# A change to a kernel

A Trainium2 kernel in raw Bass. Each change is traced through the code before it is run; then its result is given, and at the end why.

## The inputs

From the reference program:

~~~python
D_MODEL = 1024
BATCH = 1
SEQ = 256
DEPTH = 2
PLE_DIM = 256
N_HEADS = 16
HEAD_DIM = 64
ATT_DIM = N_HEADS * HEAD_DIM
NSA_KV_HEADS = 4
NSA_KV_DIM = NSA_KV_HEADS * HEAD_DIM
CMP_BLOCK = 32
CMP_STRIDE = 16
CMP_HIDDEN = 256
SEL_BLOCK = 64
SEL_TOPN = 16
WINDOW = 512
NSA_Q_BLOCK = 64
NSA_PROJ = ATT_DIM + 6 * NSA_KV_DIM + 3 * N_HEADS
MOBA_KV_HEADS = 4
MOBA_KV_DIM = MOBA_KV_HEADS * HEAD_DIM
MOBA_BLOCK = 256
MOBA_TOPK = 3
MOBA_Q_BLOCK = 16
N_GROUPS = 4
EXPERTS_PER_GROUP = 8
N_EXPERTS = N_GROUPS * EXPERTS_PER_GROUP
TOPK_IN_GROUP = 2
D_EXPERT = 128
NORM_EPS = 1e-6
FORCED_SCORE = 1e9
DEPTH_2 = 4
N_MIXERS = 3
N_SUB = 3
D_FF = 2816
MACARON_W = 0.5
N_A = (DEPTH_2 + 2) // 3
N_B = (DEPTH_2 + 1) // 3
N_C = DEPTH_2 // 3
N_A_VRES = max(N_A - 1, 0)
RW_HEAD = 64
RW_HEADS = D_MODEL // RW_HEAD
RW_DECAY_LORA = max(32, int(round(1.8 * D_MODEL ** 0.5 / 32)) * 32)
RW_AAA_LORA = max(32, int(round(1.8 * D_MODEL ** 0.5 / 32)) * 32)
RW_GN_EPS = 64e-5
MB_GROUPS = 8
def setup_inputs(seed=0):
    out = dict(first_inputs(seed))
    for name, value in second_inputs(seed + 1).items():
        if name != "x":
            out[name + "_2"] = value
    return out
def setup_inputs(seed=0):
    import zlib
    import numpy as np
    out = dict(_drawn_inputs(seed))
    spreads = {}
    factors = {'a_ck_pos': 3.877,
     'k_norm_shared': 2.956,
     'b_q_norm': 2.739,
     'moe_b_expert': 2.916,
     'rw_w1_2': 8.0,
     'rw_w2_2': 8.0,
     'rw_a0_2': 8.0,
     'rw_k_k_2': 4.356,
     'rw_k_a_2': 4.149,
     'rw_ln_w_2': 7.653,
     'rw_ln_b_2': 8.0,
     'rw_v0_2': 8.0,
     'rw_v1_2': 3.424,
     'rw_v2_2': 3.397,
     'mb_conv_b_2': 8.0,
     'mb_D_2': 5.038,
     'mb_norm_g_2': 5.744,
     'sw_q_norm_2': 8.0,
     'sw_k_norm_2': 8.0,
     'sw_sinks_2': 200.0}
    for name, (base, spread) in spreads.items():
        noise = np.random.default_rng([zlib.crc32(name.encode()), seed]).standard_normal(out[name].shape)
        drawn = base * np.exp(spread * noise) if base else spread * noise
        out[name] = jnp.asarray(drawn.astype(out[name].dtype))
    for name, factor in factors.items():
        out[name] = (out[name] * factor).astype(out[name].dtype)
    return out
~~~

## The kernel

This version passes the check below. Parts that the changes do not touch are left out, as marked.

~~~python
from contextlib import ExitStack
import itertools
import numpy as np
import concourse.bass as bass
import concourse.mybir as mybir
from concourse.alu_op_type import AluOpType as ALU
F32 = mybir.dt.float32
FR = mybir.dt.float32r
I32 = mybir.dt.int32
ACT = mybir.ActivationFunctionType
AX = mybir.AxisListType
T = 256
D = 1024
KD = 8
SLOT = 3072
NSLOT = 4
PIECE = 1024
NPIECE = 8
# ... lines 19 to 77 left out
class Layout:
# ... lines 79 to 86 left out
    def chunk(self, rows, cols, fn):
        at = self.size
        self.chunks.append((at, rows, cols, fn))
        self.size += rows * cols
        return at
# ... lines 92 to 150 left out
    def up(self, *events, by=1):
        self.count += by
        for event in events:
            self.value[event] = self.count
        return self.sem, by
# ... lines 156 to 161 left out
    def then_inc(self, sem, by):
        return self
class Engine:
    def __init__(self, real, identity):
        self.real, self.identity, self.seen = real, identity, {}
    def wait_ge(self, sem, value):
        if self.real is not None and value > self.seen.get(sem.name, 0):
            self.real.wait_ge(sem, value)
            self.seen[sem.name] = value
    def tt(self, out, a, b, op):
        return self.real.tensor_tensor(out, a, b, op) if self.real else Uncounted()
    def ts(self, out, a, s1, s2, op0, op1=None):
        if not self.real:
            return Uncounted()
        if op1 is None:
            return self.real.tensor_scalar(out, a, s1, None, op0)
        return self.real.tensor_scalar(out, a, s1, s2, op0, op1)
    def stt(self, out, a, s, b, op0, op1):
        if not self.real:
            return Uncounted()
        return self.real.scalar_tensor_tensor(out=out, in0=a, scalar=s, in1=b, op0=op0, op1=op1)
# ... lines 183 to 197 left out
    def act(self, out, a, func, bias=0.0, scale=1.0, accum=None):
        if not self.real:
            return Uncounted()
        return self.real.activation(out, a, func, bias=bias, scale=scale, accum_out=accum)
    def mm(self, out, l, r, start, stop, skip=False):
        if not self.real:
            return Uncounted()
        return self.real.matmul(out, l, r, start=start, stop=stop, skip_group_check=skip)
# ... lines 206 to 215 left out
        self.at, self.off, self.rows, self.cols, self.dst, self.freed = at, off, rows, cols, dst, []
class Piece:
    def __init__(self, at, raw, hi, lo, chunk, by, old, after):
        self.at, self.raw, self.hi, self.lo, self.chunk = at, raw, hi, lo, chunk
        self.by, self.old, self.after = by, old, after
# ... lines 221 to 227 left out
        self.ms, self.pieces, self.due = ms, pieces, due
class Lin:
    def __init__(self, st, name, kt, groups):
        self.st, self.name, self.kt, self.groups = st, name, kt, groups
# ... lines 232 to 236 left out
def build_program(nc, stop=None):
    consts, ccol = shape_constants()
    L = Layout()
    pcol = plan_params(L)
    ctx = ExitStack()
    NC = consts.shape[1]
    def sb(name, cols, dt=F32, rows=128):
        return ctx.enter_context(nc.sbuf_tensor(name, [rows, cols], dt))
    signals = []
    def signal(name):
        signals.append(Signal(ctx.enter_context(nc.semaphore(name))))
        return signals[-1]
    product, scored, turned, summed, small = (signal(n) for n in ("product", "scored", "turned", "summed", "small"))
    w_hi, x_hi, a_out, a_step = (signal(n) for n in ("w_hi", "x_hi", "a_out", "a_step"))
    w_lo_v, x_lo, v_out, x_new, v_ada, v_step = (
# ... lines 252 to 256 left out
    hT = sb("hT", 2048)
    sq = sb("sq", 2048)
    vfirst = sb("vfirst", 2048)
    prm = sb("prm", L.cols)
# ... lines 261 to 264 left out
    rsb = sb("rsb", 256)
# ... lines 266 to 271 left out
    both_rows, both_cw = sb("both_rows", 32, FR), sb("both_cw", 256, FR)
# ... lines 273 to 275 left out
    with ExitStack() as other:
        def sc(name, cols, dt):
            return other.enter_context(nc.sbuf_tensor(name, [128, cols], dt))
# ... lines 279 to 283 left out
    with ExitStack() as other:
        other.enter_context(nc.sbuf_tensor("below_hz", [128, 4096], F32))
# ... lines 286 to 288 left out
    def v3(t, c0, n, w):
        return t[:, c0:c0 + n * w].rearrange("p (n w) -> p n w", w=w)
# ... lines 291 to 293 left out
    def pc(name, i=0, n=1, rows=128):
        return prm[0:rows, pcol[name] + i:pcol[name] + i + n]
    ident = C("ident")
    X3, H3, Q3 = (v3(t, 0, 8, T) for t in (xT, hT, sq))
    Hh, Hl = v3(hx, 0, 8, T), v3(hx, 2048, 8, T)
# ... lines 299 to 329 left out
    def bank(*key):
        return pb[where.get(key, 0)]
    chunks, slot_user, npieces = [], {}, [0]
    def chunk(rows, cols, fn):
        assert cols <= SLOT
        at = len(chunks)
        i = at % NSLOT
        chunks.append(Chunk(at, L.chunk(rows, cols, fn), rows, cols, ring[0:rows, i * SLOT:i * SLOT + cols]))
        return chunks[-1]
# ... lines 339 to 344 left out
    def piece(raw, c, slot, by, after):
        at = npieces[0]
        npieces[0] += 1
        n = 1
        for d in raw.shape[1:]:
            n *= d
        hi, lo = (wp[:, (2 * slot + j) * PIECE:(2 * slot + j) * PIECE + n] for j in range(2))
        if len(raw.shape) == 3:
            hi, lo = (a.rearrange("p (k n) -> p k n", k=raw.shape[1]) for a in (hi, lo))
        p = Piece(at, raw, hi, lo, c, by, slot_user.get(slot), after)
        slot_user[slot] = p
        c.freed += [({"v": w_lo_v, "g": w_lo_g}[who], ("piece", at)) for who in by]
        return p
    class Weights:
# ... lines 359 to 365 left out
        def one(self, raw, c):
            slot = self.slots[self.n % len(self.slots)]
            self.n += 1
            by = "g" if self.lead and self.n % 2 else "vg" if self.share else "v"
            return piece(raw, c, slot, by, self.after), slot
        def pieces(self, specs):
# ... lines 372 to 399 left out
        def take(self, n):
            early = []
            if len(self.ahead) < n:
                early = self.more(max(n, len(self.slots)) - len(self.ahead))
# ... lines 404 to 406 left out
        def lin(self, name):
# ... lines 408 to 410 left out
            while done < N // 128:
                got, early = self.take(parts)
# ... lines 413 to 417 left out
        def tokens(self):
            got, early = self.take(self.specs[self.si][1] // 512)
# ... lines 420 to 422 left out
    def split_hi(e, pieces):
        for p in pieces:
            if p.after is not None:
                e.wait_ge(*p.after[0][p.after[1]])
            if p.old is not None:
                e.wait_ge(*product["used", p.old.at])
            e.wait_ge(*landed(p.chunk))
            e.act(p.hi, p.raw, ACT.Copy).then_inc(*w_hi.up(("piece", p.at)))
    def split_lo_v(e, pieces):
        for p in pieces:
            if "v" in p.by:
                e.wait_ge(*w_hi["piece", p.at])
                e.tt(p.share(p.lo, "v"), p.share(p.raw, "v"), p.share(p.hi, "v"), ALU.subtract).then_inc(
                    *w_lo_v.up(("piece", p.at)))
    def split_lo_g(e, pieces):
        for p in pieces:
            if "g" in p.by:
                e.wait_ge(*w_hi["piece", p.at])
                e.tt(p.share(p.lo, "g"), p.share(p.raw, "g"), p.share(p.hi, "g"), ALU.subtract).then_inc(
                    *w_lo_g.up(("piece", p.at)))
# ... lines 443 to 449 left out
        e.mm(out, w[0], x[0], start, False, skip=True)
        e.mm(out, w[0], x[1], False, False, skip=True)
        return e.mm(out, w[1], x[0], False, stop, skip=True)
    def lin_pe(e, lin, x, ready, freed, behind=lambda m: None):
# ... lines 454 to 470 left out
    def squares_dve(e, lin, dst, at=0):
# ... lines 472 to 476 left out
    def squares_act(e, lin, dst, sq3, at=0):
# ... lines 478 to 536 left out
        ps = bk.take(e, (st, "scale"), (v_out, (st, "scale")))
# ... lines 538 to 541 left out
    def norm_dve(e, st):
# ... lines 543 to 553 left out
        e.copy(rsb[:, :], bank(st, "scale")[:, 0:T]).then_inc(*v_out.up((st, "scale")))
    def scaled_dve(e, st, tag, lo, gain):
        e.wait_ge(*v_out[st, "scale"])
        for k in range(KD + 1):
            if k < KD:
                if tag == "q":
                    e.wait_ge(*x_lo[st, "kv", k])
                e.stt(H3[:, k, :], X3[:, k, :], gain(k), rsb[:, :], ALU.mult, ALU.mult).then_inc(
                    *v_step.up((st, tag, "h", k)))
            if k > 0:
                e.wait_ge(*x_hi[st, tag, k - 1])
                e.tt(lo[:, k - 1, :], H3[:, k - 1, :], hi_of(lo)[:, k - 1, :], ALU.subtract).then_inc(
                    *x_lo.up((st, tag, k - 1)))
    def scaled_act(e, st, tag, hi):
        for k in range(KD):
            e.wait_ge(*v_step[st, tag, "h", k])
            e.act(hi[:, k, :], H3[:, k, :], ACT.Copy).then_inc(*x_hi.up((st, tag, k)))
    def hi_of(lo):
        return {id(Hl): Hh, id(Zl): Zh}[id(lo)]
    def adaln_gains_dve(e, st, l, s):
        e.wait_ge(*v_ada["mods", 24 * (l + 1) - 1])
        e.ts(gs[:, 0:8], mods[:, l * 72 + s * 24 + 8:l * 72 + s * 24 + 16], 1.0, None, ALU.add).then_inc(*v_step.up())
        e.wait_ge(*v_step.last)
        e.tt(gs[:, 0:8], gs[:, 0:8], pc(f"ng{l}{s}", 0, 8), ALU.mult).then_inc(*v_step.up((st, "gains")))
    def adaln_dve(e, st, l, s, halves):
        e.wait_ge(*v_out[st, "scale"])
        e.wait_ge(*v_step[st, "gains"])
        for k in range(KD + 1 if halves else KD):
            if k < KD:
                e.stt(H3[:, k, :], X3[:, k, :], gs[:, k:k + 1], rsb[:, :], ALU.mult, ALU.mult).then_inc(
                    *v_step.up((st, "h", k)))
            if halves and k > 0:
                e.wait_ge(*x_hi[st, "h", k - 1])
                e.stt(Hl[:, k - 1, :], H3[:, k - 1, :], mod(l, s, 0, k - 1), Hh[:, k - 1, :], ALU.add,
                      ALU.subtract).then_inc(*x_lo.up((st, "h", k - 1)))
    def adaln_act(e, st, l, s, dst):
        e.wait_ge(*v_ada["mods", 24 * (l + 1) - 1])
        for k in range(KD):
            e.wait_ge(*v_step[st, "h", k])
            e.act(dst[:, k, :], H3[:, k, :], ACT.Identity, bias=mod(l, s, 0, k)).then_inc(*x_hi.up((st, "h", k)))
    ada = []
# ... lines 595 to 602 left out
    def ada_act(e, i, st):
        w = ada[i][2].dst.rearrange("p (k n) -> p k n", k=8)
        e.wait_ge(*x_new[st - 1, 7])
        e.wait_ge(*a_step["cact"])
        if i:
            e.wait_ge(*summed["ada", i - 1])
        e.wait_ge(*landed(ada[i][2]))
        for n in range(2):
            e.act(ada_acc[:, n * 384:(n + 1) * 384], w[:, n, :], ACT.Copy, scale=cact[:, n:n + 1]).then_inc(
                *a_step.up(("ada", i, n)))
    def ada_dve(e, i):
        w = ada[i][2].dst.rearrange("p (k n) -> p k n", k=8)
        acc = [ada_acc[:, n * 384:(n + 1) * 384] for n in range(2)]
        for k in range(2, 8):
            if k < 4:
                e.wait_ge(*a_step["ada", i, k % 2])
            else:
                e.wait_ge(*v_ada["part", i, k - 2])
            e.stt(acc[k % 2], w[:, k, :], cact[:, k:k + 1], acc[k % 2], ALU.mult, ALU.add).then_inc(
# ... lines 622 to 624 left out
    def ada_pe(e, i):
        ps = bk.take(e, ("ada", i), (v_ada, ("mods", i)))
# ... lines 627 to 629 left out
        ins.then_inc(*summed.up(("ada", i)))
    def ada_mods_dve(e, i):
        l, c, _ = ada[i]
        e.wait_ge(*summed["ada", i])
        e.tt(mods[:, l * 72 + c * 3:l * 72 + c * 3 + 3], bank("ada", i)[:, 0:3], pc(f"ada_b{l}", c * 3, 3),
             ALU.add).then_inc(*v_ada.up(("mods", i)))
    stages = []
    def early(st):
        return stages[st].first if st < len(stages) else []
    def stage(st):
        s = Stage()
        s.st = st
        assert st == len(stages)
        stages.append(s)
# ... lines 644 to 670 stand in the diff
    eh = [ex[:, i * 512:i * 512 + 256] for i in range(3)]
# ... lines 672 to 678 stand in the diff
            key = (st, "glu", u)
            ps = bk.take(e, key, (v_out, key))
            if u == 0:
                pair = g.pieces[u][0:2]
                for p in pair:
                    split_ready(e, p)
                for k in range(KD):
                    for sig, event in ready(k):
                        e.wait_ge(*sig[event])
                    for b, p in enumerate(pair):
                        ins = mm3(e, ps[:, b * T:(b + 1) * T], part((p.hi, p.lo), k * 128), in_hx(k), k == 0 == b,
                                  k == KD - 1)
                ins.then_inc(*product.up(("used", pair[0].at), ("used", pair[1].at), key))
                return
            for b, p in enumerate(g.pieces[u][0:2]):
                split_ready(e, p)
                for k in range(KD):
                    for sig, event in ready(k):
# ... lines 697 to 702 stand in the diff
            e.wait_ge(*x_lo[st, "cwT"])
            e.mm(ps[:, 0:T], both_rows[:, u:u + 1].to_broadcast([128, 128]), cw, True, True).then_inc(*summed.up(key))
        def down(u):
            p = g.pieces[u][2]
            split_ready(e, p)
            e.wait_ge(*x_lo[st, "hid", u])
            for m in range(8):
                if u == 0 and m % 2 == 0:
                    y = bk.hold(e, m // 2, (st, "y", m // 2), (x_new, (st, m + 1)))
                y = pb[m // 2]
                ins = mm3(e, y[:, (m % 2) * T:(m % 2 + 1) * T], part((p.hi, p.lo), m * 128), (eh[u % 3], el[u % 3]),
                          u == 0 and m % 2 == 0, u == g.units - 1)
                if m % 2:
                    ins.then_inc(*product.up((st, "down", u, m), *([("used", p.at)] if m == 7 else [])))
        for u in range(g.units):
            products(u)
            if u < len(hooks):
# ... lines 720 to 800 stand in the diff
            e.wait_ge(*product[st, "down", g.units - 1, m | 1])
# ... lines 802 to 808 stand in the diff
        for k in range(count):
            sig, event = ready(k)
            e.wait_ge(*sig[event])
            ins = e.mm(ps[base:base + 16, 0:n], half_select(k), sq3[:, k, :], k == 0, k == count - 1)
        ins.then_inc(*summed.up((key, "sum")))
    def head_var_dve(e, key, base, n, mult, add, op1=ALU.add):
        e.wait_ge(*summed[key, "sum"])
        e.wait_ge(*v_step.last)
        ps = bank(key, "sum")[base:base + 16, 0:n]
        if mult is None:
            e.ts(nv[base:base + 16, 0:n], ps, add, None, op1).then_inc(*v_step.up((key, "sum")))
        else:
            e.ts(nv[base:base + 16, 0:n], ps, mult, add, ALU.mult, op1).then_inc(*v_step.up((key, "sum")))
    def head_spread_pe(e, key, k, rows, base, n, root, freed):
        ps = bk.take(e, (key, "spread", k), freed)
        e.wait_ge(*v_step[root])
        e.mm(ps[:, 0:n], half_spread(k, base), rows, True, True).then_inc(*summed.up((key, "spread", k)))
    def head_gain_dve(e, key, k, dst, gain, n):
        e.wait_ge(*summed[key, "spread", k])
        e.stt(dst[:, k, :], dst[:, k, :], gain, bank(key, "spread", k)[:, 0:n], ALU.mult, ALU.mult).then_inc(
            *v_out.up((key, "unit", k)))
    class Unit:
        def __init__(self, h, q, k, bias, v, sink=None, gate=None, first=True, last=True, extra=(), q_key=None, k_key=None,
                     ready=()):
            self.h, self.q, self.k, self.bias, self.v, self.sink, self.gate = h, q, k, bias, v, sink, gate
            self.first, self.last, self.extra, self.q_key, self.k_key, self.ready = first, last, extra, q_key, k_key, ready
# ... lines 835 to 842 left out
    def attention_pe(e, st, units, off):
        bk.use([2, 3, 4, 5, 6, 7])
        for i in range(len(units) + 5):
# ... lines 846 to 871 left out
            if 0 <= n < len(units):
                ps = bk.take(e, (st, "p", n), (a_out, (st, "p", n)))
                b = att_scores(off, n)
                e.wait_ge(*v_step[st, "unit", n])
# ... lines 876 to 881 left out
    def attention_act(e, st, units, off):
        for i in range(len(units) + 5):
            m = finished(units, i - 5)
            if m is not None:
                e.wait_ge(*product[st, "o", m])
                e.act(Hh[:, m, :], bank(st, "o", m)[:, 0:T], ACT.Copy).then_inc(*x_hi.up((st, "o", m)))
# ... lines 888 to 902 left out
    def attention_dve(e, st, units, off, bias_ready=None):
# ... lines 904 to 950 left out
    def nsa(st):
        S = stage(st)
        W = lambda a, b: (lambda I: np.asarray(I["a_w_in"])[0][:, a:b])
        dup = lambda a: (lambda I, n0, n1: dup_heads(W(a, a + 256)(I))[:, n0:n1])
        cut = lambda a: (lambda I, n0, n1: W(a + n0, a + n1)(I))
# ... lines 956 to 965 left out
        c_gate = raw_chunk(128, 384, lambda I: ktiles(head_cols(W(2560, 2608)(I))), (product, (st, "gate", 1)))
# ... lines 967 to 982 left out
        hid = {name: v3(wk, a_off + 1088 + n * 120, 2, 60) for n, name in enumerate(("ck", "cv"))}
        vv = (("vS", vS), ("vW", vW))
        gain_k = lambda k: pc(f"a_k{1 + k // 2}")
        units = []
        for h in range(16):
            g, r = HEADS[h] // 4, slice(64 * (h % 2), 64 * (h % 2) + 64)
            for b, (name, v_) in enumerate(vv):
                units.append(Unit(
                    h, qT[r, h // 2, :], kT[r, 2 * b + g // 2, :], bias[h],
                    lambda kb, v_=v_, g=g: v_[:, kb, g * 64:(g + 1) * 64],
                    gate=lambda qb, h=h, b=b: gts[:, qb, h * 3 + 1 + b:h * 3 + 2 + b], first=b == 0, last=b == 1,
                    extra=[(vc[:, g * 64:(g + 1) * 64], pct[:, h, :])], q_key=((st, "q"), "unit", h // 2),
                    k_key=((st, "k"), "unit", 2 * b + g // 2),
                    ready=[(a_out, (st, name, 1)), (v_out, (st, "pc", 1, 3))]))
# ... lines 997 to 1138 left out
        def act(e):
            split_hi(e, w.first)
            norm_act(e, st)
            scaled_act(e, st, "h", Hh)
            for name in ("ck", "cv"):
                due_hi(e, l_win[name])
            for n in range(2):
                squares_act(e, l_k[n], kT[:, 2 * n:2 * n + 2], ksq[:, 2 * n:2 * n + 2])
            for name in ("ck", "cv"):
                for m in range(2):
                    e.wait_ge(*product[st, name + "1", m])
                    e.act(hid[name][:, m, :], bank(st, name + "1", m)[:, 0:60], ACT.Gelu_apprx_tanh).then_inc(
                        *a_out.up((st, name + "1", m)))
            e.wait_ge(*v_out[st, "kc", 0])
            e.act(csq[:, 0, :], kcT[:, 0, :], ACT.Square).then_inc(*a_step.up((st, "kc", 0)))
            squares_act(e, l_q, qT, Q3)
            tokens_act(e, "gate", gts, 48, ACT.Sigmoid)
            tokens_act(e, "vS", vS, 256, ACT.Copy)
            for qb in range(2):
                if qb == 0:
                    tokens_act(e, "vW", vW, 256, ACT.Copy)
                e.wait_ge(*v_step[st, "cdiff", qb])
                e.act(cs, cs, ACT.Exp).then_inc(*a_step.up((st, "cexp", qb)))
            attention_act(e, st, units, a_off)
            split_hi(e, w_out.first)
            last_hi(e, l_out)
# ... lines 1165 to 1171 left out
        S.pe, S.dve, S.act, S.pool = pe, dve, act, pool
    def grouped(st, slots_in, w_kv, w_q, x_kv, t_kv, x_q, t_q, a_off, w_o, slots_out, early, gains, bias, sinks, bias_ready):
# ... lines 1174 to 1182 left out
        units = []
        for h in range(16):
            g, r = HEADS[h] // 4, slice(64 * (h % 2), 64 * (h % 2) + 64)
            units.append(Unit(h, qT[r, h // 2, :], kT[r, g // 2, :], bias(h),
                              lambda kb, g=g: vv[:, kb, g * 64:(g + 1) * 64], sink=sinks(h) if sinks else None,
                              q_key=((st, "q"), "unit", h // 2), k_key=((st, "k"), "unit", g // 2),
                              ready=[(a_out, (st, "v", 1))]))
# ... lines 1190 to 1223 left out
        def act(e):
            squares_act(e, l_k, kT, ksq)
            squares_act(e, l_q, qT, Q3)
            for tb in range(2):
                e.wait_ge(*product[st, "v", tb])
                if tb == 0:
                    e.wait_ge(*summed[(st, "k"), "sum"])
                e.act(vv[:, tb, :], bank(st, "v", tb)[:, 0:256], ACT.Copy).then_inc(*a_out.up((st, "v", tb)))
            split_hi(e, w_out.first)
            attention_act(e, st, units, a_off)
            last_hi(e, l_out)
# ... lines 1235 to 1242 left out
    def moba(st):
        S = stage(st)
# ... lines 1245 to 1259 left out
        def act(e):
            norm_act(e, st)
            scaled_act(e, st, "kv", Hh)
            scaled_act(e, st, "q", Zh)
            A.act(e)
# ... lines 1265 to 1267 left out
        S.pe, S.dve, S.act, S.pool = pe, dve, act, pool
    def swa(st, l):
        S = stage(st)
        W = lambda a, b: (lambda I: np.asarray(I["sw_w_qkv_2"])[0][:, a:b])
        A = grouped(st, range(3, 8), W(1024, 1536), W(0, 1024), in_hx, "h", in_hx, "h", 3072,
                    lambda I: np.asarray(I["sw_w_o_2"])[0], range(3, 8), 3, ("sw_q", "sw_k"), lambda h: C("swa"),
                    lambda h: pc("sinks", h), None)
# ... lines 1275 to 1284 left out
        def act(e):
            norm_act(e, st)
            adaln_act(e, st, l, 1, Hh)
            A.act(e)
        def pool(e):
            A.pool(e)
        S.pe, S.dve, S.act, S.pool = pe, dve, act, pool
    def moe(st, l, slot0, after):
        S = stage(st)
        def unit(I, u):
# ... lines 1295 to 1302 stand in the diff
            o += n
            a = sq[:, o - n:o]
# ... lines 1305 to 1311 stand in the diff
        pr, el_ = take(64), take(16)
        m1, eq1, cum1, oh1 = take(2), take(16), take(16), take(16)
        el2 = take(16)
        m2, eq2, cum2, oh2 = take(2), take(16), take(16), take(16)
        e2, den, wgt, cw = take(2), take(2), take(16), take(64)
        flat = lambda a: a.rearrange("p b n -> p (b n)")
        across = lambda a, n: a.to_broadcast([128, 2, n])
        ready = lambda k: [(x_lo, (st, "h", k))]
        def pe(e):
            def norm_and_logits():
                bk.hold(e, 0, (st, "var"), (v_step, (st, "var")))
                for k in range(KD):
                    e.wait_ge(*g_step[st, "square", k])
# ... lines 1325 to 1332 stand in the diff
                e.wait_ge(*v_step[st, "lgT"])
                for b in range(2):
                    ins = e.tp(bank(st, "lgt")[:, b * 36:(b + 1) * 36], lgT[:, b * 128:(b + 1) * 128])
                ins.then_inc(*turned.up((st, "lgt")))
            def weights_by_expert():
                bk.hold(e, 3, (st, "cwt"), (v_out, (st, "cwT")))
                e.wait_ge(*v_step[st, "cw"])
# ... lines 1340 to 1346 stand in the diff
            e.tt(eq, src, across(mx, n), ALU.is_equal).then_inc(*v_step.up())
            e.wait_ge(*v_step.last)
            for b in range(2):
                ins = e.scan(cum[:, b, :], ones[:, 0:n], eq[:, b, :])
            ins.then_inc(*v_step.up())
            e.wait_ge(*v_step.last)
            e.stt(oh, cum, 1.0, eq, ALU.is_equal, ALU.mult).then_inc(*v_step.up((st, event)))
            e.wait_ge(*v_step[st, event])
        def choose(e):
            gl = lg[:, :, 0:4]
            e.wait_ge(*v_out[st, "lgt"])
            first_max(e, gl, 4, gm, geq, gcum, goh, "group")
            e.tt(ge, gl, across(gm, 4), ALU.subtract).then_inc(*v_step.up((st, "ge")))
# ... lines 1360 to 1364 left out
            for b in range(2):
                ins = e.tt(p4[:, b], lg[:, b, 4:36].rearrange("p (g e) -> p e g", g=4),
                           goh[:, b, :].unsqueeze(1).to_broadcast([128, 8, 4]), ALU.mult)
# ... lines 1368 to 1372 left out
            e.stt(el2, oh1, -3e38, el_, ALU.mult, ALU.add).then_inc(*v_step.up())
            e.wait_ge(*v_step.last)
            first_max(e, el2, 8, m2, eq2, cum2, oh2, "second")
            e.tt(e2, m2, m1, ALU.subtract).then_inc(*v_step.up((st, "e2")))
            e.wait_ge(*a_step[st, "e2"])
            e.ts(den, e2, 1.0, None, ALU.add).then_inc(*v_step.up())
# ... lines 1379 to 1382 left out
            c4 = cw.rearrange("p b (g e) -> p b g e", g=4)
            for b in range(2):
                e.stt(wgt[:, b, :], oh2[:, b, :], e2[:, b], oh1[:, b, :], ALU.mult, ALU.add).then_inc(*v_step.up())
                e.wait_ge(*v_step.last)
                e.ts(wgt[:, b, :], wgt[:, b, :], den[:, b], None, ALU.mult).then_inc(*v_step.up())
                e.wait_ge(*v_step.last)
                ins = e.tt(c4[:, b], goh[:, b, :].unsqueeze(2).to_broadcast([128, 4, 8]),
                           wgt[:, b, :].unsqueeze(1).to_broadcast([128, 4, 8]), ALU.mult)
# ... lines 1391 to 1402 stand in the diff
                newton(e, rsb[:, :], nv[:, :], nm[:, :], nt[:, :], (st, "rs"))
                e.wait_ge(*v_step[st, "rs"])
                e.wait_ge(*summed[st, "lg"])
# ... lines 1406 to 1439 stand in the diff
                e.tt(Q3[:, k, :], X3[:, k, :], X3[:, k, :], ALU.mult).then_inc(*g_step.up((st, "square", k)))
            glu_pool(e, G_)
        S.pe, S.dve, S.act, S.pool = pe, dve, act, pool
    def ffn(st, l, s, w, slot0, after=None):
        S = stage(st)
        def unit(I, u):
            wi, wo = np.asarray(I["ffn_w_in_2"])[l, w], np.asarray(I["ffn_w_out_2"])[l, w]
# ... lines 1447 to 1453 stand in the diff
        def dve(e):
            adaln_gains_dve(e, st, l, s)
            norm_sums_dve(e, st)
            norm_dve(e, st)
            adaln_dve(e, st, l, s, True)
            e.ts(gs[:, 8:16], mods[:, l * 72 + s * 24 + 16:l * 72 + s * 24 + 24], 0.5, None, ALU.mult).then_inc(
                *v_step.up((st, "half")))
            def finish(m, ps):
                e.wait_ge(*v_step[st, "half"])
                e.stt(X3[:, m, :], ps, gs[:, 8 + m:9 + m], X3[:, m, :], ALU.mult, ALU.add).then_inc(*x_new.up((st, m)))
            glu_dve(e, G_, finish)
        def act(e):
            norm_act(e, st)
            adaln_act(e, st, l, s, Hh)
            glu_act(e, G_)
        def pool(e):
            glu_pool(e, G_)
        S.pe, S.dve, S.act, S.pool = pe, dve, act, pool
    def ple(st, l):
        S = stage(st)
        pT = pc(f"p{l}", 0, 512)
# ... lines 1475 to 1477 left out
        S.first = w.first
        l_gate, l_proj = w.lin("gate"), w.lin("proj")
# ... lines 1480 to 1484 left out
        def dve(e):
# ... lines 1486 to 1489 left out
            for g in l_proj.groups:
                split_lo_v(e, g.due if g is not l_proj.groups[-1] else early(st + 1))
                for m in g.ms:
                    e.wait_ge(*product[st, "proj", m])
                    e.wait_ge(*a_out[st, "gate", m])
# ... lines 1495 to 1497 left out
                    e.tt(X3[:, m, :], X3[:, m, :], Q3[:, m, :], ALU.add).then_inc(*x_new.up((st, m)))
        def act(e):
            norm_act(e, st)
            scaled_act(e, st, "h", Hh)
            e.act(ph, pT, ACT.Copy).then_inc(*x_hi.up((st, "p")))
            for g in l_gate.groups:
                split_hi(e, g.due)
                for m in g.ms:
                    e.wait_ge(*product[st, "gate", m])
                    e.act(Q3[:, m, :], bank(st, "gate", m)[:, 0:T], ACT.Sigmoid).then_inc(*a_out.up((st, "gate", m)))
            last_hi(e, l_proj)
        def pool(e):
            e.wait_ge(*x_hi[st, "p"])
            e.tt(pl, pT, ph, ALU.subtract).then_inc(*g_step.up((st, "p")))
            due_lo_g(e, l_gate)
            last_lo_g(e, l_proj)
        S.pe, S.dve, S.act, S.pool = pe, dve, act, pool
    def mamba(st, l):
        S = stage(st)
# ... lines 1517 to 1521 left out
        S.first = w.first
# ... lines 1523 to 1537 left out
        dst = lambda c: xsT[:, c, :] if c < 16 else (BT if c < 24 else CT)[:, c % 8, :]
        yh, yl = (lambda m: (Hh, Zh)[m // 8][:, m % 8, :]), (lambda m: (Hl, Zl)[m // 8][:, m % 8, :])
        ready = lambda c: (x_lo, (st, "h", c))
# ... lines 1541 to 1650 left out
        def dve(e):
# ... lines 1652 to 1716 left out
            def low(m):
                if m % 2 == 0:
                    e.wait_ge(*x_hi[st, "o", m])
                    e.tt(yl(m), xsT[:, m, :], yh(m), ALU.subtract).then_inc(*x_lo.up((st, "o", m)))
# ... lines 1721 to 1729 left out
        def act(e):
# ... lines 1731 to 1736 left out
            def silu(c):
                e.wait_ge(*v_step[st, "conv", c])
                e.act(dst(c), acc[c % 3], ACT.Silu).then_inc(*a_step.up((st, "silu", c)))
# ... lines 1740 to 1783 left out
        S.pe, S.dve, S.act, S.pool = pe, dve, act, pool
    def rwkv(st, l, j):
        S = stage(st)
# ... lines 1787 to 1801 left out
        S.first = w.first
# ... lines 1803 to 2006 left out
        def act(e):
# ... lines 2008 to 2024 left out
            def hidden(name, n, dst, rows, func):
                e.wait_ge(*product[st, name, n])
                e.act(dst, bank(st, name, n)[0:rows, 0:T], func).then_inc(*a_out.up((st, name, n)))
# ... lines 2028 to 2088 left out
        def pair_pe(e, m, n, mem):
# ... lines 2090 to 2185 left out
            for c in range(4):
                hf, c2 = divmod(c, 2)
                rs, cs = slice(64 * c2, 64 * c2 + 64), slice(c * 64, (c + 1) * 64)
# ... lines 2189 to 2227 left out
        def pair_dve(e, m, n, mem):
# ... lines 2229 to 2269 left out
            for c in range(4):
                hf, c2 = divmod(c, 2)
                rs = slice(64 * c2, 64 * c2 + 64)
# ... lines 2273 to 2359 left out
        S.pe, S.dve, S.act, S.pool = pe, dve, act, pool
# ... lines 2361 to 2461 left out
~~~

## The check

Each version is built for the chip and then run in the instruction-level simulator with its race detector on. The run must end, and the outputs must be finite and agree with the reference within bounds. A version can fail by a data race, a semaphore race, a deadlock, NaN or inf, wrong values, a read of memory that it has not written, or a refusal by the build. The simulator fills memory that was never written with NaN and refuses most reads of bytes that still belong to an earlier tile.

## Change 1, to the kernel above

~~~diff
--- before.py
+++ after.py
@@ -644,27 +644,38 @@
         return s
     def plan_glu(st, units, first, unit, slot0, after):
         g = Stage()
-        g.st, g.units, g.first, g.pieces, g.ada, g.summed = st, units, first, [], {}, {}
+        g.st, g.units, g.first, g.pieces, g.split, g.rest, g.ada, g.summed = st, units, first, [], [], [], {}, {}
         slot = itertools.count(slot0)
-        def fetch(bys):
-            u = len(g.pieces)
-            c = chunk(128, 3072, lambda I: unit(I, u))
+        loaded = []
+        def part_of(u, j):
+            c = loaded[u]
+            p = piece(c.dst[:, j * PIECE:(j + 1) * PIECE], c, next(slot) % NPIECE, ("v", "vg", "g")[j], after)
+            g.pieces[u].append(p)
+            return p
+        def fetch():
+            u = len(loaded)
+            loaded.append(chunk(128, 3072, lambda I: unit(I, u)))
             g.pieces.append([])
-            for j, by in enumerate(bys):
-                g.pieces[u].append(piece(c.dst[:, j * PIECE:(j + 1) * PIECE], c, next(slot) % NPIECE, by, after))
-        fetch(("v", "vg", "g"))
+            g.split.append([part_of(u, 0), part_of(u, 1)])
+            if u > first or first == 0:
+                g.split[u].append(part_of(u, 2))
+            elif u == first:
+                g.rest += [part_of(u - 1, 2), part_of(u, 2)]
+            elif u:
+                g.split[u].append(part_of(u - 1, 2))
+        fetch()
         pend = None
         for u in range(units):
             if u < first:
-                fetch(("v", "vg", "g"))
+                fetch()
             if u % 2 and pend is not None:
                 g.summed[u], pend = pend, None
             if u >= first and u != first and u + 1 < units or first == u == 0:
-                fetch(("v", "vg", "g"))
+                fetch()
             if u % 2 == 0 and u >= first:
                 pend = g.ada[u] = plan_ada()
             if first == u > 0:
-                fetch(("v", "vg", "g"))
+                fetch()
         assert len(g.pieces) == units
         return g
     sg = [sq[:, 768 + i * 256:768 + (i + 1) * 256] for i in range(3)]
@@ -672,7 +683,7 @@
     el = [ex[:, i * 512 + 256:(i + 1) * 512] for i in range(3)]
     def part(halves, c):
         return [a[:, c:c + 128] for a in halves]
-    def glu_pe(e, g, ready, hooks=(), cw=None):
+    def glu_pe(e, g, ready, hooks=(), cw=None, middle=None):
         st = g.st
         bk.use([4, 5, 6, 7])
         def products(u):
@@ -697,6 +708,8 @@
                         e.wait_ge(*sig[event])
                     ins = mm3(e, ps[:, b * T:(b + 1) * T], part((p.hi, p.lo), k * 128), in_hx(k), k == 0, k == KD - 1)
                 ins.then_inc(*product.up(("used", p.at), *([key] if b else [])))
+                if b == 0 and u == g.first > 0:
+                    middle()
         def spread(u):
             key = (st, "cw", u)
             ps = bk.take(e, key, (v_out, key))
@@ -720,81 +733,75 @@
                 hooks[u]()
             if u in g.summed:
                 ada_pe(e, g.summed[u])
-            if u >= g.first:
+            if u == g.first > 0:
+                for n in range(u):
+                    spread(n)
+                for n in range(u):
+                    down(n)
+                spread(u)
+            elif u >= g.first:
                 if cw is not None:
-                    for n in range(0 if u == g.first else u, u + 1):
-                        spread(n)
-                for n in range(0, u) if u == g.first else [u - 1]:
-                    down(n)
+                    spread(u)
+                if u:
+                    down(u - 1)
         down(g.units - 1)
         bk.use(range(8))
     def glu_act(e, g, hooks=(), cw=False):
         st = g.st
-        def hidden(u):
-            n = u % 3
-            ps = bank(st, "glu", u)
+        def silu(u):
             if cw:
                 e.wait_ge(*v_step[st, "gate", u])
-                e.act(sg[n], sg[n], ACT.Silu).then_inc(*a_out.up((st, "silu", u)))
+                e.act(sg[u % 3], sg[u % 3], ACT.Silu).then_inc(*a_out.up((st, "silu", u)))
             else:
                 e.wait_ge(*product[st, "glu", u])
                 if u >= 3:
                     e.wait_ge(*product[st, "down", u - 3, 7])
-                e.act(sg[n], ps[:, 0:T], ACT.Silu).then_inc(*a_out.up((st, "silu", u)))
+                e.act(sg[u % 3], bank(st, "glu", u)[:, 0:T], ACT.Silu).then_inc(*a_out.up((st, "silu", u)))
+        def high(u):
             if u >= 3:
                 e.wait_ge(*product[st, "down", u - 3, 7])
             e.wait_ge(*v_out[st, "cw" if cw else "glu", u])
-            e.act(eh[n], sg[n], ACT.Copy).then_inc(*x_hi.up((st, "hid", u)))
+            e.act(eh[u % 3], sg[u % 3], ACT.Copy).then_inc(*x_hi.up((st, "hid", u)))
         for u in range(g.units):
             if u < len(hooks):
-                hooks[u]()
-            elif u + 1 < g.units and u != g.first or g.first == 0 == u:
-                split_hi(e, g.pieces[u + 1])
-            elif u + 1 == g.units:
-                split_hi(e, early(st + 1))
+                hooks[u](silu, high)
+                continue
+            split_hi(e, g.split[u + 1] if u + 1 < g.units else early(st + 1))
             if g.ada.get(u) is not None:
                 ada_act(e, g.ada[u], st)
-            if u >= g.first:
-                for n in range(0 if u == g.first else u, u + 1):
-                    hidden(n)
-            if u == g.first > 0:
-                split_hi(e, g.pieces[u + 1])
+            silu(u)
+            high(u)
     def glu_dve(e, g, finish, hooks=(), cw=False):
         st = g.st
-        def hidden(u):
-            n = u % 3
-            ps = bank(st, "glu", u)
-            if cw:
-                pcw = bank(st, "cw", u)
-                e.wait_ge(*product[st, "glu", u])
-                e.wait_ge(*v_step[st, "rs"])
-                if u >= 3:
-                    e.wait_ge(*product[st, "down", u - 3, 7])
-                e.tt(sg[n], ps[:, 0:T], rsb[:, :], ALU.mult).then_inc(*v_step.up((st, "gate", u)))
-                e.wait_ge(*a_out[st, "silu", u])
-                e.tt(sg[n], sg[n], ps[:, T:2 * T], ALU.mult).then_inc(*v_out.up((st, "glu", u)))
-                e.wait_ge(*v_out[st, "glu", u])
-                e.wait_ge(*summed[st, "cw", u])
-                e.tt(sg[n], sg[n], pcw[:, 0:T], ALU.mult).then_inc(*v_out.up((st, "cw", u)))
-            else:
-                e.wait_ge(*a_out[st, "silu", u])
-                e.tt(sg[n], sg[n], ps[:, T:2 * T], ALU.mult).then_inc(*v_out.up((st, "glu", u)))
+        def gate(u):
+            e.wait_ge(*product[st, "glu", u])
+            e.wait_ge(*v_step[st, "rs"])
+            if u >= 3:
+                e.wait_ge(*product[st, "down", u - 3, 7])
+            e.tt(sg[u % 3], bank(st, "glu", u)[:, 0:T], rsb[:, :], ALU.mult).then_inc(*v_step.up((st, "gate", u)))
+        def up(u):
+            e.wait_ge(*a_out[st, "silu", u])
+            e.tt(sg[u % 3], sg[u % 3], bank(st, "glu", u)[:, T:2 * T], ALU.mult).then_inc(*v_out.up((st, "glu", u)))
+        def weigh(u):
+            e.wait_ge(*v_out[st, "glu", u])
+            e.wait_ge(*summed[st, "cw", u])
+            e.tt(sg[u % 3], sg[u % 3], bank(st, "cw", u)[:, 0:T], ALU.mult).then_inc(*v_out.up((st, "cw", u)))
+        def low(u):
             e.wait_ge(*x_hi[st, "hid", u])
-            e.tt(el[n], sg[n], eh[n], ALU.subtract).then_inc(*x_lo.up((st, "hid", u)))
+            e.tt(el[u % 3], sg[u % 3], eh[u % 3], ALU.subtract).then_inc(*x_lo.up((st, "hid", u)))
         for u in range(g.units):
             if u < len(hooks):
-                hooks[u]()
-            elif u + 1 < g.units and u != g.first or g.first == 0 == u:
-                split_lo_v(e, g.pieces[u + 1])
-            elif u + 1 == g.units:
-                split_lo_v(e, early(st + 1))
+                hooks[u](gate, up, weigh, low)
+                continue
+            split_lo_v(e, g.split[u + 1] if u + 1 < g.units else early(st + 1))
             if g.ada.get(u) is not None:
                 ada_dve(e, g.ada[u])
-            if u >= g.first:
-                for n in range(0 if u == g.first else u, u + 1):
-                    hidden(n)
-            if u == g.first > 0:
-                split_lo_v(e, g.pieces[u + 1])
+            if cw:
+                gate(u)
+            up(u)
+            if cw:
+                weigh(u)
+            low(u)
             if u in g.summed:
                 ada_mods_dve(e, g.summed[u])
         for m in range(8):
@@ -802,7 +809,9 @@
             finish(m, pb[m // 2][:, (m % 2) * T:(m % 2 + 1) * T])
     def glu_pool(e, g):
         for u in range(1, g.units):
-            split_lo_g(e, g.pieces[u])
+            split_lo_g(e, g.split[u])
+            if u == g.first:
+                split_lo_g(e, g.rest)
         split_lo_g(e, early(g.st + 1))
     def head_sums_pe(e, key, base, sq3, n, count, ready):
         ps = bk.take(e, (key, "sum"), (v_step, (key, "sum")))
@@ -1295,8 +1304,8 @@
             a = ktiles(np.asarray(I["moe_w_gate"])[l, u])
             b = ktiles(np.asarray(I["moe_w_up"])[l, u])
             return np.concatenate([a, b, np.asarray(I["moe_w_down"])[l, u]], 1)
-        G_ = plan_glu(st, 32, 2, unit, slot0, after)
-        S.first = G_.pieces[0]
+        G_ = plan_glu(st, 32, 3, unit, slot0, after)
+        S.first = G_.split[0]
         o = 0
         def take(n):
             nonlocal o
@@ -1305,7 +1314,7 @@
             return a.rearrange("p (b n) -> p b n", b=2)
         lg = take(72)
         lgT, cwT = sq[0:36, 1536:1792], sq[0:32, 1792:2048]
-        wr = v3(prm, pcol[f"moe_w{l}"], 8, 36)
+        wr, wrg = v3(prm, pcol[f"moe_w{l}"], 8, 36), v3(hT, 0, 8, 36)
         gain = lambda k: pc(f"ln_ffn{l}", k)
         gm, geq, gcum, goh = take(2), take(8), take(8), take(8)
         ge, gw = take(8), take(2)
@@ -1325,8 +1334,9 @@
                     ins = e.mm(bank(st, "var")[:, 0:T], ones[:, 0:128], Q3[:, k, :], k == 0, k == KD - 1)
                 ins.then_inc(*summed.up((st, "var")))
                 bk.hold(e, 1, (st, "lg"), (v_out, (st, "lg")))
+                e.wait_ge(*v_step[st, "router"])
                 for k in range(KD):
-                    ins = e.mm(bank(st, "lg")[0:36, 0:T], wr[:, k, :], H3[:, k, :], k == 0, k == KD - 1)
+                    ins = e.mm(bank(st, "lg")[0:36, 0:T], wrg[:, k, :], X3[:, k, :], k == 0, k == KD - 1)
                 ins.then_inc(*summed.up((st, "lg")))
             def logits_by_token():
                 bk.hold(e, 2, (st, "lgt"), (v_out, (st, "lgt")))
@@ -1340,7 +1350,7 @@
                 for b in range(2):
                     ins = e.tp(bank(st, "cwt")[0:32, b * 128:(b + 1) * 128], cw[:, b, :])
                 ins.then_inc(*turned.up((st, "cwt")))
-            glu_pe(e, G_, ready, (norm_and_logits, logits_by_token, weights_by_expert), both_cw[:, :])
+            glu_pe(e, G_, ready, (norm_and_logits, logits_by_token), both_cw[:, :], weights_by_expert)
         def first_max(e, src, n, mx, eq, cum, oh, event):
             e.red(flat(mx), src, ALU.max).then_inc(*v_step.up())
             e.wait_ge(*v_step.last)
@@ -1391,12 +1401,15 @@
             ins.then_inc(*v_step.up((st, "cw")))
         def dve(e):
             for k in range(KD):
-                e.ts(H3[:, k, :], X3[:, k, :], gain(k), None, ALU.mult).then_inc(*v_step.up((st, "h", k)))
-                e.wait_ge(*v_step[st, "h", k])
+                e.wait_ge(*x_new[st - 1, k])
                 e.wait_ge(*x_hi[st, "h", k])
-                e.tt(Hl[:, k, :], H3[:, k, :], Hh[:, k, :], ALU.subtract).then_inc(*x_lo.up((st, "h", k)))
-            def norm_and_logits():
-                split_lo_v(e, G_.pieces[1])
+                e.stt(Hl[:, k, :], X3[:, k, :], gain(k), Hh[:, k, :], ALU.mult, ALU.subtract).then_inc(
+                    *x_lo.up((st, "h", k)))
+            e.tt(wrg, wr, pc(f"ln_ffn{l}", 0, 8).unsqueeze(2).to_broadcast([128, 8, 36]), ALU.mult).then_inc(
+                *v_step.up((st, "router")))
+            def norm_and_logits(gate, up, weigh, low):
+                for u in (1, 2, 3):
+                    split_lo_v(e, G_.split[u])
                 e.wait_ge(*summed[st, "var"])
                 e.wait_ge(*v_step.last)
                 e.ts(nv[:, :], bank(st, "var")[:, 0:T], 1.0 / D, 1e-6, ALU.mult, ALU.add).then_inc(*v_step.up((st, "var")))
@@ -1406,34 +1419,59 @@
                 e.tt(lgT, bank(st, "lg")[0:36, 0:T], rsb[0:36, :], ALU.mult).then_inc(*v_out.up((st, "lg")))
                 e.wait_ge(*v_out[st, "lg"])
                 e.ts(lgT, lgT, pc(f"moe_b{l}", 0, 1, 36), None, ALU.add).then_inc(*v_step.up((st, "lgT")))
-            def logits_by_token():
+            def choice(gate, up, weigh, low):
                 e.wait_ge(*turned[st, "lgt"])
                 e.copy(lg, bank(st, "lgt")[:, 0:72].rearrange("p (b n) -> p b n", b=2)).then_inc(*v_out.up((st, "lgt")))
-                split_lo_v(e, G_.pieces[2])
                 choose(e)
-            def weights_by_expert():
+            def gates(gate, up, weigh, low):
+                for u in range(3):
+                    gate(u)
+            def weighed(gate, up, weigh, low):
                 e.wait_ge(*turned[st, "cwt"])
                 e.tt(cwT, bank(st, "cwt")[0:32, 0:T], rsb[0:32, :], ALU.mult).then_inc(*v_out.up((st, "cwT")))
+                up(0)
                 e.wait_ge(*x_hi[st, "cwT"])
                 e.tt(both_cw[32:64, :], cwT, both_cw[0:32, :], ALU.subtract).then_inc(*x_lo.up((st, "cwT")))
+                up(1)
+                up(2)
+                for u in range(3):
+                    weigh(u)
+                    if u:
+                        low(u - 1)
+                low(2)
+                split_lo_v(e, G_.split[4])
+                gate(3)
+                up(3)
+                weigh(3)
+                low(3)
             def finish(m, ps):
                 e.tt(X3[:, m, :], X3[:, m, :], ps, ALU.add).then_inc(*x_new.up((st, m)))
-            glu_dve(e, G_, finish, (norm_and_logits, logits_by_token, weights_by_expert), True)
+            glu_dve(e, G_, finish, (norm_and_logits, choice, gates, weighed), True)
         def act(e):
             for k in range(KD):
                 e.wait_ge(*x_new[st - 1, 7])
                 e.act(Hh[:, k, :], X3[:, k, :], ACT.Copy, scale=gain(k)).then_inc(*x_hi.up((st, "h", k)))
-            def norm_and_logits():
-                split_hi(e, G_.pieces[1])
-            def logits_by_token():
-                split_hi(e, G_.pieces[2])
+            def three_units(silu, high):
+                for u in (1, 2, 3):
+                    split_hi(e, G_.split[u])
+            def choice(silu, high):
                 for name, a in (("ge", ge), ("e2", e2)):
                     e.wait_ge(*v_step[st, name])
                     e.act(a, a, ACT.Exp).then_inc(*a_step.up((st, name)))
-            def weights_by_expert():
+                split_hi(e, G_.rest)
+            def gates(silu, high):
+                silu(0)
+            def weighed(silu, high):
                 e.wait_ge(*v_out[st, "cwT"])
                 e.act(both_cw[0:32, :], cwT, ACT.Copy).then_inc(*x_hi.up((st, "cwT")))
-            glu_act(e, G_, (norm_and_logits, logits_by_token, weights_by_expert), True)
+                silu(1)
+                silu(2)
+                for u in range(3):
+                    high(u)
+                split_hi(e, G_.split[4])
+                silu(3)
+                high(3)
+            glu_act(e, G_, (three_units, choice, gates, weighed), True)
         def pool(e):
             for k in range(KD):
                 e.wait_ge(*x_new[st - 1, k])
@@ -1447,7 +1485,7 @@
             return np.concatenate([ktiles(wi[:, u * 128:(u + 1) * 128]),
                                    ktiles(wi[:, 2816 + u * 128:2816 + (u + 1) * 128]), wo[u * 128:(u + 1) * 128]], 1)
         G_ = plan_glu(st, 22, 0, unit, slot0, after)
-        S.first = G_.pieces[0]
+        S.first = G_.split[0]
         def pe(e):
             norm_pe(e, st)
             glu_pe(e, G_, lambda k: [(x_lo, (st, "h", k))])
~~~

### Trace

1. Hunks in order.
- `plan_glu`: adds `g.split` and `g.rest`; with `first` > 0, unit u's third piece is deferred while u ≤ `first`. The `plan_ada()` line keeps `u % 2 == 0 and u >= first`.
- `glu_pe`: new `middle` callback between the two products of unit `first`; all spreads now precede the catch-up downs. Banks 4-7 and 0-3.
- `glu_act`, `glu_dve`: `hidden` is split into `silu/high` and `gate/up/weigh/low`; hooks now replace whole trips. Buffers `sg`, `eh`, `el`.
- `glu_pool`: splits `g.split[u]`, plus `g.rest` at u == `first`.
- `moe`: `first` goes from 2 to 3; `wrg` occupies hT columns 0..287; the logits multiply `wrg` by `X3`; `Hl` comes from one `stt`; there are four DVE/ACT hooks and two PE hooks.
- `ffn`: `S.first = G_.split[0]`.

2. Pieces for the MoE, numbered from slot 0. Fetch 0 gives p0, p1. Fetch 1 gives p2, p3 and (0,2)=p4. Fetch 2 gives p5, p6 and (1,2)=p7. Fetch 3 gives p8, p9 in slots 0, 1, with rest (2,2)=p10 and (3,2)=p11 in slots 2, 3. Fetch 4 gives p12..p14 in slots 4..6. `g.pieces[u][2]` is always the down piece, because parts 0 and 1 are appended first. p8 and p9 wait for p0 and p1, which product 0 uses. p10 and p11 wait for p2 and p3, which product 1 uses. p12 waits for p4, which down(0) uses. Unit 5 starts at p15 in slot 7, waiting for p7 (down(1)). In unit 6, p18 and p19 wait for downs 2 and 3.

3. Does ACT's wait for down(0) before `split_hi(e, G_.split[4])` close a cycle? In `weighed`, ACT does `high(0..2)` first. On PE, trip 3 runs products(3) with `middle`, spreads 0-2, downs 0-2, then spread(3). Products 0-3 fill four banks, so spread(n) needs the bank freed by `v_out glu n`, that is up(n). DVE runs up(0), the `cwT` low half, up(1), up(2), weigh(0), weigh(1), low(0), weigh(2), low(1), low(2). All three spreads are satisfied before the first down, and all lows precede DVE's `split_lo_v(e, G_.split[4])`. Down(0) therefore completes. Spread(3) needs up(3), which follows gate(3) (down(0) done) and silu(3). No cycle here.

4. Could `middle` deadlock? It waits for `v_step cw`, which `choice` produces from logits already transposed in PE hook 1. Product 3's pieces are split by ACT hook 0, waiting only for products 0 and 1. Bank 3 is held for `cwt` and released through `v_out cwT` ahead of the y accumulation. ACT's `split_hi(e, G_.rest)` and Pool's `split_lo_g(e, g.rest)` need w_hi and products 0 and 1 only. This closes.

5. Ring of four chunks. Unit 4 reuses unit 0's chunk, whose (0,2) piece is split in `split[1]`. Unit 5 reuses unit 1's, split in `split[2]`. The next chunks need the rest pieces, split at hook 1 on ACT and trip 3 on Pool. No cycle is found.

6. Units 0-2 occupy `sg[0..2]`; gate(3) rewrites `sg[0]` after `product down 0,7`, and high(3) waits likewise for `eh[0]`. gate(0) overwrites squares at sq 768 onward; DVE has already waited for `summed var`, so those reads ended. Closed.

7. `wrg` is written by DVE under `("router")`, and PE waits for it. The product `(wr·gain)ᵀX` equals the former `wrᵀ(gain·X)`. The `stt` for `Hl` takes SBUF tensors and a per-partition scalar. `x_new[st-1, k]` orders X3, and the `x_hi` wait before it implies `x_new 7`. All operands start at partition 0, so the quadrant hang rule in the Trainium skill's VectorE page is not met.

8. Now the `plan_ada` line under the new `first`. With `first` = 2 and 32 units, the even u ≥ 2 are 2..30: 15 modulation chunks per MoE. With `first` = 3 they are 4..30: 14. Each is summed on the next odd trip, so the pairing itself is intact (30 to 31). Is the total still enough for its consumers?

9. The need: `mods` gets three columns per chunk at `l * 72 + c * 3`, so there are 24 chunks per layer, and `adaln_gains_dve` waits for `v_ada["mods", 24 * (l + 1) - 1]`. With DEPTH_2 = 4 the last layer (l = 3) needs index 95, that is 96 chunks done before its first sublayer's gains. The supply: two MoE stages (DEPTH = 2) and, per second-model layer, two FFNs of 22 units with `first` = 0, each planning u = 0, 2, ..., 20, that is 11.

10. Running totals before each layer, old: 30, 52, 74, 96 against needs 24, 48, 72, 96. The old total met the last need exactly. New: 28, 50, 72, 94 against 24, 48, 72, 96. Layers 0-2 hold, layer 2 exactly. Layer 3 lacks chunks 94 and 95.

11. Where do 94 and 95 go? `plan_ada` lies in lines left out. Callers test its result against None, consistent with a cap once all chunks are planned. On that reading the first FFN of layer 3 plans them at u = 0 and u = 2. Their `ada_mods_dve` runs inside `glu_dve`, at u = 1 and u = 3. But in `ffn.dve`, `adaln_gains_dve(e, st, l, s)` stands first and waits for `("mods", 95)`, which that same DVE queue increments only later. `Engine.wait_ge` drops a wait only if the value was already seen, and 95 is new. The counts come from a pass with `real` None, so the value exists and the wait is emitted.

12. Could another engine satisfy it? `v_ada` is raised by `ada_dve` and `ada_mods_dve`, both DVE. ACT's `adaln_act` waits for the same event. The Trainium skill states that VectorE's queue is strict FIFO, so the later increments cannot pass the wait. A call of `plan_ada` in an omitted stage would lift the total; none is printed, and the exact old balance of 96 argues against one.

13. The remaining places: in the FFN `first` = 0 puts three pieces in every split, as before, and `S.first` matches. Trip 3 has no `g.ada` entry and no `g.summed` entry, so skipping ada work in hook trips loses nothing.

14. Weighing: the reordered MoE pipeline, piece slots and ring all close. The shift of `first` to an odd number silently drops one modulation chunk per MoE, leaving 94 where layer 3 needs 96. DVE would then wait on its own later increment on every schedule. The forecast is a hang, with the omitted `plan_ada` callers as the remaining doubt.

Verdict before the run: it deadlocks (chance of passing: 13 in 100).

### Result

The version deadlocked.

~~~text
DeadlockException: Deadlock detected!
simulate(): machine quiescent with 37 timeline(s) still parked — deadlock:
  core 0 I-1579: parked on SemWait { wait: SyncWait { sync_type: semaphore, id: 109, ant_name: Some("w_lo_v"), wait_mode: sem_ge_imm, wait_value: Some(557), wait_reg: None }, receive_overhead_ns: 0 }
  core 0 I-26046: parked on SemWait { wait: SyncWait { sync_type: semaphore, id: 114, ant_name: Some("v_step"), wait_mode: sem_ge_imm, wait_value: Some(1235), wait_reg: None }, receive_overhead_ns: 29 }
  core 0 I-39894: parked on SemWait { wait: SyncWait { sync_type: semaphore, id: 113, ant_name: Some("v_ada"), wait_mode: sem_ge_imm, wait_value: Some(768), wait_reg: None }, receive_overhead_ns: 7 }
[cut]
~~~

## Trying a fix

Steps 8 to 12 found this fault. The parked wait on `v_ada` for 768 fits `("mods", 95)`: 96 chunks at a likely eight increments each. Raising `first` to 3 leaves 94 chunks before layer 3, so each MoE must plan one more, in a trip no hook replaces.

~~~diff
--- before.py
+++ after.py
@@ -669,9 +669,9 @@
             if u < first:
                 fetch()
-            if u % 2 and pend is not None:
+            if pend is not None:
                 g.summed[u], pend = pend, None
             if u >= first and u != first and u + 1 < units or first == u == 0:
                 fetch()
-            if u % 2 == 0 and u >= first:
+            if (u % 2 == 0 or u == first + 2) and u >= first:
                 pend = g.ada[u] = plan_ada()
             if first == u > 0:
~~~

The MoE then plans chunks at 4, 5 and 6, each summed one trip later, and 15 in all, so the totals are 30, 52, 74, 96 again. The FFN plan is unchanged. At trip 5 ACT waits for the sum of trip 4's chunk, which PE issues after product 5 and which needs nothing later from ACT or DVE. The new risks are that back-to-back use of `ada_acc`, the bank rotation, and a fault in the reordered MoE that the hang hid. Chance of passing: 82 in 100.

The patched version passed the check.

The pass confirms that one more chunk per MoE ends the hang; it was not run on a chip. The patch cures the fault and keeps `first` = 3, but gives up slack: ACT's trip 5 waits for the sum of trip 4's chunk. "must plan one more, in a trip no hook replaces" is too strong: a hook could call `ada_act` and `ada_dve` itself. Eight increments per chunk rests partly on left-out lines, as "likely" admits.

## Why change 1 failed

The deciding rule is the code's own wait order, with the skill's strict FIFO for VectorE: a wait in `adaln_gains_dve` cannot be met by an increment that stands later in the same queue. Before the change the even `first` met `u % 2 == 0`, and the total equalled the last need with nothing to spare. By that rule a chip would hang as well; not run there.

The trace in hindsight. The forecast was right. Steps 8 to 11 decided it, and their totals recount correctly.

Step 1, "all spreads now precede the catch-up downs": only spreads 0-2 do; `spread(u)` for u = 3 follows downs 0-2, as step 3 has it.

Step 4, "waiting only for products 0 and 1": p8 and p9 wait on p0 and p1, product 0 alone; the same hook also splits p2 to p7, whose earlier slot users, if any, belong to earlier stages. Likewise the rest pieces p10 and p11 wait on p2 and p3, product 1 alone.

Step 7, "the `x_hi` wait before it": in the loop that wait follows the `x_new` wait and stands before the `stt`. The order of the data is unharmed.

Step 11's cap and planning of 94 and 95 rested on left-out `plan_ada`, and steps 9, 10 and 12 on unprinted stage order and callers. The runs support the count: the parked value fits 96 chunks, and the patched version, with one more chunk per MoE, passes.

To carry over. When a change alters which trips of a loop plan work, as a shifted start index under a parity condition does, recount what is planned over the whole program and compare what comes before each consumer with its need, especially where the old total was exact.
